# A change to a kernel

A Trainium2 kernel in Tile. Each change is traced through the code before it is run; then its result is given, and at the end why.

## The inputs

From the reference program:

~~~python
D_MODEL = 1024
BATCH = 1
SEQ = 256
DEPTH = 2
CTX_LEN = 256
GRID_W = 64
HEAD_DIM = 64
ATTN_WIDTH = D_MODEL // 2
SGU_WIDTH = D_MODEL // 4
FOURIER_WIDTH = D_MODEL // 4
MIX_WIDTH = ATTN_WIDTH + SGU_WIDTH + FOURIER_WIDTH
N_Q_HEADS = ATTN_WIDTH // HEAD_DIM
N_KV_HEADS = N_Q_HEADS // 4
KV_WIDTH = N_KV_HEADS * HEAD_DIM
SGU_HEAD_DIM = 64
N_SGU_HEADS = SGU_WIDTH // SGU_HEAD_DIM
FOURIER_GROUP_DIM = 64
N_FOURIER_GROUPS = FOURIER_WIDTH // FOURIER_GROUP_DIM
IN_WIDTH = ATTN_WIDTH + 2 * KV_WIDTH + 2 * SGU_WIDTH + FOURIER_WIDTH
Q_END = ATTN_WIDTH
K_END = Q_END + KV_WIDTH
V_END = K_END + KV_WIDTH
U_END = V_END + SGU_WIDTH
G_END = U_END + SGU_WIDTH
WINDOW = 128
BLOCK = 128
CHUNK = 128
D_FF = 4 * D_MODEL
ROPE_THETA = 10000.0
EPS = 1e-6
NEG_INF = -1e30
DEPTH_2 = 1
PLE_DIM = 256
LRU_WIDTH = D_MODEL
LRU_BLOCKS = 8
LRU_BLOCK = LRU_WIDTH // LRU_BLOCKS
CONV_WIDTH = 4
LRU_C = 8.0
LRU_A_MIN = 0.9
LRU_A_MAX = 0.999
GLA_HEADS = 4
GLA_RANK = 16
GLA_TAU = 16.0
def setup_inputs(seed=0):
    out = dict(first_inputs(seed))
    for name, value in second_inputs(seed + 1).items():
        if name != "x":
            out[name + "_2"] = value
    return out
def setup_inputs(seed=0):
    import zlib
    import numpy as np
    out = dict(_drawn_inputs(seed))
    spreads = {}
    factors = {'sink': 8.0,
     'b_sgu': 7.235,
     'g_sgu': 36.945,
     'ln2_g_2': 8.696,
     'ln2_b_2': 8.138,
     'w_ple_gate_2': 23.648,
     'b_ple_gate_2': 200.0,
     'p_2': 5.972,
     'w_ple_2': 5.931}
    for name, (base, spread) in spreads.items():
        noise = np.random.default_rng([zlib.crc32(name.encode()), seed]).standard_normal(out[name].shape)
        drawn = base * np.exp(spread * noise) if base else spread * noise
        out[name] = __import__('jax').numpy.asarray(drawn.astype(out[name].dtype))
    for name, factor in factors.items():
        out[name] = (out[name] * factor).astype(out[name].dtype)
    return out
~~~

## The kernel

This version passes the check below. Parts that the changes do not touch are left out, as marked.

~~~python
import math
from contextlib import ExitStack
import numpy as np
import concourse.bass as bass
import concourse.tile as tile
from concourse import mybir
from concourse._compat import with_exitstack
F32 = mybir.dt.float32
F32R = mybir.dt.float32r
U8 = mybir.dt.uint8
U32 = mybir.dt.uint32
I32 = mybir.dt.int32
AF = mybir.ActivationFunctionType
ALU = mybir.AluOpType
AX = mybir.AxisListType
PSUM = bass.MemoryType.PSUM
P = 128
D = 1024
S = 256
T = 512
KC = 8
NE = 32
CAP = 64
EPS = 1e-6
EPS5 = 1e-5
ALPHA = 2.0 ** 0.25
XS = (256, 512, 1)
CS = (0, 256, 0)
ORDER = ("kv small q a2 t2 a3 t2 a0 t2 a1 t2 t1 u t1 g t2 f dft sx fx sc fc m1x m2x m0x m1c m2c m0c ox oc",
         "small q kv a2 t2 a3 t2 t1 u t1 g t2 f dft sx fx m1x m2x m0x ox")
BIG = 16
LEVELS = (64, 32, 16, 8, 4, 2, 1)
PRM = {}
# ... lines 34 to 41 left out
NPRM = _off
def constants():
# ... lines 44 to 66 left out
    col = np.tile(np.arange(64), 4).astype(f)
# ... lines 68 to 91 left out
    out["iota"] = np.concatenate([np.tile(np.arange(S), (P, 1)), np.arange(P)[:, None]], 1).astype(f)
    return out
def cols(v):
    v = np.asarray(v)
    return v.reshape(-1, P).T
def kmajor(w, n):
    k, m = w.shape
    return np.ascontiguousarray(w.reshape(k // P, P, m // n, n).transpose(2, 1, 0, 3))
def layout(i):
    A = {}
# ... lines 102 to 106 left out
    def put(name, blocks):
        o, n = PRM[name]
        prm[:, o:o + n] = np.concatenate(blocks, 1)
# ... lines 110 to 134 left out
    A["b_sgu"] = i["b_sgu"]
    w2 = i["w_in_2"][0]
    sp = np.cumsum([0, 1024, 1024, 512, 512, 1024, 1024, 16, 1024, 1024])
    seg = [w2[:, sp[n]:sp[n + 1]] for n in range(9)]
    A["w_in2"] = np.concatenate([kmajor(seg[n], 256) for n in (2, 3, 0, 4, 1, 7, 8, 5)])
    A["w_glr"] = np.ascontiguousarray(seg[6].reshape(KC, P, 16).transpose(1, 0, 2))
# ... lines 141 to 156 left out
def bcast(ap, parts):
    return bass.AP(tensor=ap.tensor, offset=ap.offset, ap=[[0, parts]] + list(ap.ap))
class Emit:
    def __init__(self, tc, A, out, cap=CAP):
        self.tc, self.nc, self.A, self.out, self.cap = tc, tc.nc, A, out, cap
        self.flip = 0
    def run(self):
        with ExitStack() as top:
            tc = self.tc
            self.turn = 0
            self.w1 = self.ring(top, "w1", 4, "right")
            self.rings = [self.w1] * 4
            self.cst = top.enter_context(tc.tile_pool(name="cst", bufs=1, side="left"))
            with ExitStack() as sx:
                self.xp = sx.enter_context(tc.tile_pool(name="xp", bufs=1, side="left"))
                self.load_consts()
                with ExitStack() as s1:
                    self.tm = s1.enter_context(tc.tile_pool(name="tm1", bufs=2, side="left"))
                    self.c1 = s1.enter_context(tc.tile_pool(name="c1", bufs=1, side="left"))
                    self.yp = s1.enter_context(tc.tile_pool(name="yp", bufs=3, side="left"))
                    self.wh = s1.enter_context(tc.tile_pool(name="wh1", bufs=3, side="left"))
                    self.ps = s1.enter_context(tc.tile_pool(name="ps1", bufs=2, space=PSUM))
                    self.hp = s1.enter_context(tc.tile_pool(name="hp", bufs=2, side="left"))
                    self.block1()
                self.keep = top.enter_context(tc.tile_pool(name="keep", bufs=1, side="right"))
                self.h1 = self.keep.tile([P, 2, D], F32, name="h1")
                self.io = self.const("iota", [P, S + 1], pool=self.keep)
                self.bu = self.const("b_up", [P, 512], pool=self.keep)
                self.oh0 = self.keep.tile([P, 2, 64], F32, name="oh0")
                s2, s5 = ExitStack(), ExitStack()
                self.late = s2.enter_context(tc.tile_pool(name="late", bufs=1, side="right"))
                self.tm = s2.enter_context(tc.tile_pool(name="tm2", bufs=2, side="right"))
                self.pg = top.enter_context(tc.tile_pool(name="pg", bufs=2, space=PSUM))
                self.ps = s2.enter_context(tc.tile_pool(name="ps2", bufs=3, space=PSUM))
                self.wh = s5.enter_context(tc.tile_pool(name="wh2", bufs=3, side="right"))
                with ExitStack() as s3:
                    self.b2 = s3.enter_context(tc.tile_pool(name="b2", bufs=1, side="left"))
                    self.block2()
            self.w2 = self.ring(top, "w2", 9, "left")
            yp = s5.enter_context(tc.tile_pool(name="y2", bufs=1, side="right"))
            self.y2 = [yp.tile([P, KC, S], F32R, name="y" + e) for e in ("hi", "lo")]
# ... lines 198 to 200 left out
            s5.close()
            self.w3 = self.ring(top, "w3", 5, "left")
            self.tick(5)
            self.block2_end()
# ... lines 205 to 209 left out
    def ring(self, st, name, n, side):
        pool = st.enter_context(self.tc.tile_pool(name=name, bufs=n, side=side))
        return pool
    def const(self, name, shape, dt=F32, pool=None, q=None):
        t = (pool or self.cst).tile(shape, dt, name="c_" + name)
        (q or self.nc.scalar).dma_start(t, self.A[name])
        return t
    def load_consts(self):
        nc, A, cst = self.nc, self.A, self.cst
        self.xT = self.xp.tile([P, KC, T], F32, tag="x", name="xT")
# ... lines 220 to 222 left out
        self.ones = cst.tile([P, P], F32, name="ones")
        nc.vector.memset(self.ones, 1.0)
        self.nhalf = cst.tile([P, 1], F32, name="nhalf")
        nc.vector.memset(self.nhalf, -0.5)
        self.rk = cst.tile([P, 2, NE], F32, name="rk")
        self.G = cst.tile([P, 2, NE], F32, name="G")
        self.GT = cst.tile([NE, S], F32, name="GT")
        self.sp = cst.tile([P, 8], F32, name="sp")
        self.cnt = cst.tile([1, 1], I32, name="cnt")
        self.cum = cst.tile([P, NE], F32, name="cum")
        self.ex = cst.tile([P, NE], F32, name="ex")
        self.num = cst.tile([P, NE], F32, name="num")
        self.perm = cst.tile([P, NE], F32, name="perm")
        self.pi = cst.tile([1, NE], I32, name="pi")
    def block1(self):
        nc, A = self.nc, self.A
        def load(st):
            nc.sync.dma_start(self.xT[:, :, st[0]:st[1]], A["xt"][:, :, st[0]:st[1]])
        def normed(st):
            self.xsum(st)
            R = self.spread(self.rs(self.xs[st[2]], 1.0 / D, EPS))
            x = self.ytile("xn")
            for k in range(KC):
                nc.vector.tensor_mul(x[:, k, :], self.xT[:, k, st[0]:st[1]], R[:, :S])
            return x
# ... lines 248 to 264 left out
    def pr(self, name, n=None, l=0):
        o, w = PRM[name]
        n = n or w
        return self.prm[:, o + l * n:o + l * n + n]
    def mm(self, out, lhsT, rhs, start=True, stop=True):
        self.nc.tensor.matmul(out, lhsT, rhs, start=start, stop=stop)
    def tr(self, out, in_):
        k = in_.shape[0]
        self.nc.tensor.transpose(out, in_, self.ident[:k, :k])
    def add(self, out, a, b):
        self.flip ^= 1
        (self.nc.vector if self.flip else self.nc.gpsimd).tensor_add(out, a, b)
    def bank(self, tag="mm", bufs=None, shape=(P, 512)):
        return self.ps.tile(list(shape), F32, tag=tag, name=tag, bufs=bufs)
    def aux(self):
        return self.bank("aux", 3)
    def gbank(self):
        return self.pg.tile([P, 512], F32, tag="g", name="g")
    def slot(self, pool=None):
        if pool is None:
            pool = self.rings[self.turn % len(self.rings)]
            self.turn += 1
        return pool.tile([P, 2048], F32, tag="raw", name="raw")
    def load(self, src, pool=None):
        raw = self.slot(pool)
        dst = raw
        if len(src.shape) == 3:
            dst = raw.rearrange("p (a b) -> p a b", a=src.shape[1])
        self.nc.sync.dma_start(dst, src)
        return raw
    def weight(self, src, cut):
        raw = self.load(src).rearrange("p (k n) -> p k n", n=src.shape[2])
        k, n = src.shape[1:]
        out = []
        for j in range(2):
            r = raw[:, j * k // 2:(j + 1) * k // 2, :] if cut == 0 else raw[:, :, j * n // 2:(j + 1) * n // 2]
            shape = [P] + list(r.shape[1:])
            hi = self.wh.tile(shape, F32R, tag="whi", name="whi")
            lo = self.wh.tile(shape, F32R, tag="wlo", name="wlo")
# ... lines 304 to 307 left out
    def split(self, f, hi, lo):
        self.nc.scalar.activation(hi, f, AF.Copy)
        self.nc.gpsimd.tensor_sub(lo, f, hi.bitcast(F32))
    def gemm_t(self, out, w, m, h, c0, c1, ks=range(KC), first=True, last=True):
        (wh, wl), (hh, hl) = w, h
        ks = list(ks)
        for i, k in enumerate(ks):
            a, b = wh[:, i, m * P:m * P + P], wl[:, i, m * P:m * P + P]
            self.mm(out, a, hh[:, k, c0:c1], first and i == 0, False)
            self.mm(out, a, hl[:, k, c0:c1], False, False)
            self.mm(out, b, hh[:, k, c0:c1], False, last and i == len(ks) - 1)
    def gemm_2(self, outs, w, h, c0, c1):
        for k in range(KC):
            for p, (wh, wl) in zip(outs, w):
                self.mm(p, wh[:, k, :], h[0][:, k, c0:c1], k == 0, False)
                self.mm(p, wh[:, k, :], h[1][:, k, c0:c1], False, False)
                self.mm(p, wl[:, k, :], h[0][:, k, c0:c1], False, k == KC - 1)
    def gemm_r(self, out, w, h, t0):
        hh, hl = h
        nk = w[0][0].shape[1]
        for j in range(2):
            wh, wl = w[j]
            for i in range(nk):
                k = j * nk + i
                a, b = hh[:, k, t0:t0 + P], hl[:, k, t0:t0 + P]
                self.mm(out, a, wh[:, i, :], k == 0, False)
                self.mm(out, a, wl[:, i, :], False, False)
                self.mm(out, b, wh[:, i, :], False, k == 2 * nk - 1)
    def htiles(self, n=T):
        hi = self.hp.tile([P, KC, n], F32R, tag="H", name="hhi")
        lo = self.hp.tile([P, KC, n], F32R, tag="H", name="hlo")
        return hi, lo
    def ytile(self, name):
        return self.yp.tile([P, KC, S], F32, tag="Y", name=name)
    def cols(self, sums, n=S):
        nt = n // P
        pa = self.aux()
        for q, parts in enumerate(sums):
            for t in range(nt):
                for j, s in enumerate(parts):
                    self.mm(pa[:, q * nt + t:q * nt + t + 1], s[:, t * P:t * P + P], self.ones[:, 0:1], j == 0,
                            j == len(parts) - 1)
        return pa[:, 0:nt * len(sums)]
    def rs(self, src, scale, eps):
        r = self.tm.tile([P, 4], F32, tag="r", name="r", bufs=6)[:, :src.shape[1]]
        self.nc.vector.tensor_scalar(r, src, scale, eps, op0=ALU.mult, op1=ALU.add)
        self.nc.gpsimd.tensor_tensor(r, r, self.nhalf.to_broadcast(list(r.shape)), op=ALU.pow)
        return r
    def rstd(self, parts, n, scale, eps):
        return self.spread(self.rs(self.cols([parts], n), scale, eps))
    def spread(self, r, pb=None):
        if pb is None:
            pb = self.aux()
        for t in range(r.shape[1]):
            self.tr(pb[:, t * P:t * P + P], r[:, t:t + 1].to_broadcast([P, P]))
        return pb
    def square(self, acc, src, n=2):
        nc = self.nc
        k = len(acc)
        if k < n:
            s = self.tm.tile([P, S], F32, tag="acc", name="sacc", bufs=4)
# ... lines 369 to 371 left out
        q = self.tm.tile([P, S], F32, tag="sq", name="sq", bufs=3)
# ... lines 373 to 376 left out
    def xsum(self, st):
        acc = []
        for k in range(KC):
            self.square(acc, self.xT[:, k, st[0]:st[1]])
        self.nc.vector.tensor_copy(self.xs[st[2]], self.cols([acc[:2]]))
    def pre(self, l, n, st, h, R, ks=range(KC)):
# ... lines 383 to 386 left out
        for k in ks:
            t = self.tm.tile([P, S], F32, tag="nf", name="nf")
# ... lines 389 to 393 left out
            if k % 2:
                f = self.tm.tile([P, S], F32, tag="nt", name="f")
# ... lines 396 to 399 left out
    def affine(self, l, n, st, h, x):
        nc = self.nc
        c0, c1, r = st
        g, sh = self.der[l][:, n], self.mod[l][:, 24 * n:24 * n + 8]
        for k in range(KC):
            a, b, hi = g[:, k, r:r + 1], sh[:, k, r:r + 1], h[0][:, k, c0:c1]
            f = self.tm.tile([P, S], F32, tag="nf", name="f")
            nc.scalar.activation(hi, x[:, k, :], AF.Identity, scale=a, bias=b)
            nc.vector.tensor_scalar(f, x[:, k, :], a, b, op0=ALU.mult, op1=ALU.add)
            (nc.gpsimd if k % 2 else nc.vector).tensor_sub(h[1][:, k, c0:c1], f, hi.bitcast(F32))
    def feed(self, sums, l, n, st, k, y, src, more=True):
# ... lines 411 to 414 left out
        if first:
            sums += [self.tm.tile([P, S], F32, tag="acc", name="sum%d" % i, bufs=4) for i in range(3 if more else 1)]
        q = [s if first else self.tm.tile([P, S], F32, tag="sq", name="sq", bufs=3) for s in sums]
# ... lines 418 to 425 left out
    def chain(self, st, y, sums, h=None, nxt=None):
        nc = self.nc
        c0, c1, r = st
        c = self.tm.tile([P, 3, 2], F32, tag="c", name="c")[:, :len(sums)]
# ... lines 430 to 432 left out
        if nxt:
            v = self.tm.tile([P, 2], F32, tag="r", name="v", bufs=6)
# ... lines 435 to 440 left out
        for k in range(KC):
            t = self.tm.tile([P, S], F32, tag="nt", name="nt")
# ... lines 443 to 447 left out
    def ada_setup(self):
        nc, cst = self.nc, self.c1
        sg = cst.tile([P, KC, 2], F32, name="sg")
        nc.scalar.activation(sg, self.cc, AF.Sigmoid)
        self.sil = cst.tile([P, KC, 32], F32, name="sil")
        nc.vector.memset(self.sil, 0.0)
        nc.vector.tensor_mul(self.sil[:, :, 0:2], self.cc, sg)
        self.mod = [cst.tile([P, 48, 2], F32, name="mod%d" % l) for l in range(2)]
        self.xs = [cst.tile([P, 2], F32, name="xs%d" % r) for r in range(2)]
        self.der = [cst.tile([P, 4, KC, 2], F32, name="der%d" % l) for l in range(2)]
    def ada(self, l, *gs):
        nc = self.nc
        for g in gs:
# ... lines 461 to 468 left out
            ev = self.tm.tile([P, T], F32, tag="ev", name="adev", bufs=1)
# ... lines 470 to 481 left out
    def tick(self, n=1):
        for _ in range(n):
            next(self.todo, None)
    def ada_fin(self, l, n):
        nc = self.nc
        name, sec = (("g_pre_mix", 1), ("g_pre_ff", 4), ("g_post_mix", 2), ("g_post_ff", 5))[n]
        gb = self.pr(name, 8, l)[:, :, None].to_broadcast([P, KC, 2])
        nc.vector.scalar_tensor_tensor(self.der[l][:, n], self.mod[l][:, 8 * sec:8 * sec + 8, :],
                                       1.0 if n < 2 else 0.0, gb, op0=ALU.add, op1=ALU.mult)
    def layer(self, l, streams, wkv=None):
        tc, nc, A, h = self.tc, self.nc, self.A, self.h
        with tc.tile_pool(name="mx%d" % l, bufs=1, side="left") as mx:
            m = {}
            for st in streams:
                m[st[2]] = self.ytile("mT")
            self.mixers(l, mx, h, m, wkv, ORDER[l])
        self.ff(l, streams)
    def mixers(self, l, mx, h, m, wkv, order):
# ... lines 500 to 502 left out
        qT = mx.tile([P, 4, T], F32, name="qT")
        kT = mx.tile([P, T], F32, name="kT")
        vt = mx.tile([P, 4, P], F32, name="vt")
        uT = mx.tile([P, 2, T], F32, name="uT")
        gt = mx.tile([P, 4, 256], F32, name="gt")
        ft = mx.tile([P, 4, 256], F32, name="ft")
        sk = mx.tile([P, 8], F32, name="sk")
        am = mx.tile([P, 896], F32, name="am")
        def small():
            nc.sync.dma_start(sk, bcast(A["sink"][l], P))
            nc.sync.dma_start(am, A["amask"])
        tick = self.tick
        def rope(dst):
            pr = self.aux()
            self.mm(pr[:, :256], self.rotT, dst)
            t1 = self.tm.tile([P, S], F32, tag="nt", name="rt")
            t2 = self.tm.tile([P, S], F32, tag="nf", name="rt2")
            nc.gpsimd.tensor_mul(t1, dst, self.rope[:, 0, :])
            nc.vector.tensor_mul(t2, pr[:, :256], self.rope[:, 1, :])
            nc.gpsimd.tensor_add(dst, t1, t2)
        def kv():
            w = wkv or self.weight(A["w_in"][l, 0], 1)
            vT = self.tm.tile([P, T], F32, tag="ev", name="vT", bufs=1)
# ... lines 526 to 550 left out
        def u():
            w = self.weight(A["w_in"][l, 3], 1)
            for j in range(2):
                p = self.bank()[:, :T - c0]
                self.gemm_t(p, w[j], 0, h, c0, T)
                nc.scalar.activation(uT[:, j, c0:T], p, AF.Gelu_apprx_tanh)
        def g():
            w = self.weight(A["w_in"][l, 4], 0)
            for t in range(c0 // P, 4):
                p = self.bank()[:, :256]
                self.gemm_r(p, w, h, t * P)
                nc.scalar.activation(gt[:, t, :], p, AF.Gelu_apprx_tanh)
        def f():
            w = self.weight(A["w_in"][l, 5], 0)
            for t in range(c0 // P, 4):
                p = self.bank()[:, :256]
                self.gemm_r(p, w, h, t * P)
                nc.vector.tensor_copy(ft[:, t, :], p)
        def dft():
            s = self.slot()
            nc.sync.dma_start(s[:, 0:1280], A["dft"])
            nc.sync.dma_start(s[:, 1280:1792].rearrange("p (h q) -> p h q", h=4), A["w_sgu"][l])
            for hd in range(4):
                q = hd % 2
                nc.sync.dma_start(s[64 * q:64 * q + 64, 1792 + P * (hd // 2):1920 + P * (hd // 2)],
                                  bcast(A["b_sgu"][l, hd], 64))
            self.dft = s
        def fourier(st):
            s = self.dft
            self.fourier(st, ft, s[:, 0:1024].rearrange("p (t n) -> p t n", t=2),
                         s[:, 1024:1280].rearrange("p (t n) -> p t n", t=2), m[st[2]])
        def sgu(st):
            s = self.dft
            self.sgu(mx, st, gt, uT, s[:, 1280:1792].rearrange("p (h q) -> p h q", h=4),
                     s[:, 1792:2048].rearrange("p (h q) -> p h q", h=2), self.pr("g_sgu", 2, l), m[st[2]])
        def out(st):
            y, sums = self.ytile("yT"), []
            for c in range(4):
                w = self.weight(A["w_out"][l, c], 1)
                for j in range(2):
                    p = self.bank()[:, :S]
                    self.gemm_t(p, w[j], 0, h, st[0], st[1])
                    self.feed(sums, l, 2, st, 2 * c + j, y, p)
            self.chain(st, y, sums, h, (l, 1))
# ... lines 595 to 607 left out
    def attend(self, mx, t, qT, kT, vt, sk, am, m):
# ... lines 609 to 613 left out
        for g in range(4):
# ... lines 615 to 617 left out
            s = mx.tile([P, 2, 512], F32, tag="s", name="s", bufs=2)
            z = mx.tile([P, 16], F32, tag="z", name="z", bufs=2)
# ... lines 620 to 639 left out
            if g % 2 == 0:
                pT = mx.tile([P, 8, 2, P], F32, tag="pT", name="pT", bufs=2)
# ... lines 642 to 660 left out
    def sgu(self, mx, st, gt, uT, ws, bs, gs, mT):
# ... lines 662 to 664 left out
        z = mx.tile([P, 8], F32, name="gst", tag="gst", bufs=2)
        for t in range(2):
            sq = self.tm.tile([P, 256], F32, tag="nf", name="gsq")
# ... lines 668 to 673 left out
        for hp in range(2):
# ... lines 675 to 679 left out
            tmp = self.tm.tile([P, S], F32, tag="nt", name="st")
# ... lines 681 to 684 left out
    def fourier(self, st, ft, dft_s, dft_c, mT):
        nc = self.nc
        for c in range(2):
            p = self.bank()
            for t in range(2):
                self.mm(p, ft[:, st[0] // P + t, c * P:c * P + P], dft_s[:, t, :], t == 0, t == 1)
            a = self.tm.tile([P, T], F32, tag="ev", name="fa", bufs=1)
            nc.scalar.activation(a, p, AF.Copy)
            p2 = self.bank()[:, :S]
            self.mm(p2, dft_c[:, 0, :], a[:, 0:256], True, False)
            self.mm(p2, dft_c[:, 1, :], a[:, 256:512], False, True)
            nc.vector.tensor_copy(mT[:, 6 + c, :], p2)
    def merge(self, l, mT, st, h, a, b):
        nc = self.nc
        gm = self.pr("g_mix", 8, l)
        c0, c1, _ = st
        acc = []
        for k in range(a, b):
            self.square(acc, mT[:, k, :])
        R = self.rstd(acc[:2], S, 1.0 / ((b - a) * P), EPS)
        for k in range(a, b):
            f = self.tm.tile([P, S], F32, tag="nf", name="nf")
            nc.vector.scalar_tensor_tensor(f, mT[:, k, :], gm[:, k:k + 1], R[:, 0:S], op0=ALU.mult, op1=ALU.mult)
            self.split(f, h[0][:, k, c0:c1], h[1][:, k, c0:c1])
    def ff(self, l, streams):
        tc, nc, A, h = self.tc, self.nc, self.A, self.h
        NG = 8
        both = len(streams) == 2
        lo, hi = (0, T) if both else (256, T)
        with tc.tile_pool(name="ffp%d" % l, bufs=2, side="left") as fp:
            at = {}
            def atile(g):
                if g not in at:
                    at[g] = (fp.tile([P, 4, T], F32R, tag="ah", name="ah"),
                             fp.tile([P, 4, T], F32R, tag="al", name="al"))
                return at[g]
            def up(g, c0, c1):
                ah, al = atile(g)
                n = c1 - c0
                for c in range(2):
# ... lines 725 to 728 left out
                    for j in range(2):
# ... lines 730 to 735 left out
                        r = fp.tile([P, T], F32, tag="rl", name="rl")[:, :n]
                        f = fp.tile([P, T], F32, tag="rf", name="rf")[:, :n]
# ... lines 738 to 786 left out
    def block2(self):
        tc, nc, A, bp = self.tc, self.nc, self.A, self.b2
        sm = self.const("smask", [P, 2, S], pool=bp)
        wg = self.const("w_glr", [P, KC, 16], pool=bp)
        gw = bp.tile([16, 512], F32, tag="E", name="gw")
        nc.scalar.dma_start(gw, A["gla_w"])
        x = self.xT[:, :, 256:512]
        def b4(name, bufs=1):
            return bp.tile([P, 4, S], F32, tag=name, name=name, bufs=bufs)
# ... lines 796 to 803 left out
        for k in range(KC):
            self.mm(pg[:16, :S], wg[:, k, :], x[:, k, :], k == 0, k == KC - 1)
        gl = self.tm.tile([16, S], F32, tag="nt", name="gl")
        nc.scalar.activation(gl, pg[:16, :S], AF.Copy)
# ... lines 808 to 813 left out
        xc = self.xp.tile([P, KC, S], F32, tag="x", name="xc")
        ya = self.ya = self.late.tile([P, KC, S], F32, name="ya")
# ... lines 816 to 830 left out
        lw = bp.tile([P, 2, 8, P], F32, tag="b8", name="lw", bufs=2)
        nc.scalar.dma_start(lw, A["lru_w"])
        cw, cb = self.pr("conv_w"), self.pr("conv_b")
        def conv(m, p):
            xp = bp.tile([P, S + 4], F32, tag="xp", name="xp", bufs=2)
            nc.gpsimd.memset(xp[:, 0:4], 0.0)
            nc.scalar.activation(xp[:, 4:], p, AF.Copy)
            o = xc[:, m, :]
            nc.vector.tensor_scalar(o, xp[:, 1:1 + S], cw[:, m:m + 1], cb[:, m:m + 1], op0=ALU.mult, op1=ALU.add)
            for j in range(1, 4):
                nc.vector.scalar_tensor_tensor(o, xp[:, 1 + j:1 + j + S], cw[:, 8 * j + m:8 * j + m + 1], o,
                                               op0=ALU.mult, op1=ALU.add)
        proj(conv, 4)
        self.lru(b4, lw, xc, ya)
        v = bp.tile([P, 2, D], F32, tag="b8", name="v", bufs=2)
# ... lines 846 to 868 left out
    def block2_gates(self):
        nc, ya, o = self.nc, self.ya, self.o
        def times(y, f):
            def evac(m, p):
                t = self.tm.tile([P, S], F32, tag="nt", name="tt")
                nc.scalar.activation(t, p, f)
                nc.vector.tensor_mul(y[:, m, :], y[:, m, :], t)
            return evac
        def step(evac):
            for c in range(4):
                self.proj(lambda m, p: evac(2 * c + m, p), 1)
                self.tick()
# ... lines 881 to 884 left out
        def silu(m, p):
            t = self.tm.tile([P, S], F32, tag="nt", name="sg")
            nc.scalar.activation(t, p, AF.Sigmoid)
            u = self.tm.tile([P, S], F32, tag="nf", name="su")
            nc.vector.tensor_mul(u, p, t)
            nc.gpsimd.tensor_mul(u, o[:, m, :], u)
            nc.vector.tensor_add(u, ya[:, m, :], u)
            self.split(u, yh[:, m, :], yl[:, m, :])
        step(silu)
        t = self.tm.tile([1, 4], F32, tag="r", name="ex", bufs=6)
        nc.scalar.activation(t[:, 0:1], self.ident[0:1, 0:1], AF.Exp)
    def ahead(self):
        w1, w2, w3, w4 = (lambda: self.w1), (lambda: self.w2), (lambda: self.w3), (lambda: self.w4)
        pools = iter([w2] * 9 + [w1] * 4 + [w3] * 5 + [w4] * 2 + [w2] * 4)
        self.W = {0: ([], []), 1: ([], [])}
        for _ in range(7):
            yield
        for e in range(2):
            for k in range(KC):
                self.W[e][0].append(self.up_chunk(NE - 1 - e, k, next(pools)()))
                yield
            for c in range(4):
                self.W[e][1].append(self.dn_chunk(NE - 1 - e, c, next(pools)()))
                yield
    def hsplit(self, name):
        return tuple(self.late.tile([P, KC, S], F32R, tag="H", name=name + e, bufs=2) for e in ("hi", "lo"))
    def block2_out(self):
        nc, A = self.nc, self.A
        yh, yl = self.y2
        xt = self.h1
        for nh in range(2):
            pt = [self.bank(), self.bank()]
            for kh in range(2):
                w = self.weight(A["w_out2"][kh, nh], 0)
                if nh == 1 and kh == 1:
                    self.tick(4)
                for t in range(2):
                    for j in range(2):
                        for i in range(2):
                            k = 4 * kh + 2 * j + i
                            a, b = yh[:, k, t * P:t * P + P], yl[:, k, t * P:t * P + P]
                            self.mm(pt[t], a, w[j][0][:, i, :], k == 0, False)
                            self.mm(pt[t], a, w[j][1][:, i, :], False, False)
                            self.mm(pt[t], b, w[j][0][:, i, :], False, k == KC - 1)
            for t in range(2):
                d = xt[:, t, 512 * nh:512 * nh + 512]
                nc.vector.scalar_tensor_tensor(d, d, ALPHA, pt[t], op0=ALU.mult, op1=ALU.add)
    def block2_end(self):
        nc, lp, xt = self.nc, self.late, self.h1
        hT = lp.tile([P, KC, S], F32, tag="H", name="h1T", bufs=2)
# ... lines 935 to 937 left out
        g, be = self.pr("ln1_g"), self.pr("ln1_b")
# ... lines 939 to 953 left out
    def norm_tok(self, out, src):
        nc = self.nc
        z = self.tm.tile([P, 16], F32, tag="bn", name="bn", bufs=2)
        for j in range(2):
            nc.vector.bn_stats(z[:, 6 * j:6 * j + 6], src[:, 512 * j:512 * j + 512])
        mv = z[:, 12:14]
        nc.vector.bn_aggr(mv, z[:, 0:12].rearrange("p (a b) -> p a b", b=6))
        r = z[:, 14:15]
        nc.vector.tensor_scalar(r, mv[:, 1:2], EPS5, None, op0=ALU.add)
        nc.gpsimd.tensor_tensor(r, r, self.nhalf, op=ALU.pow)
        nc.vector.tensor_scalar(out, src, mv[:, 0:1], r, op0=ALU.subtract, op1=ALU.mult)
    def gla(self, b4, q, k, b64, b128, v):
        nc, bp = self.nc, self.b2
        gf = bp.tile([P, len(LEVELS), P], F32, tag="K", name="gf", bufs=4)
        nc.scalar.dma_start(gf, self.A["gmask"])
        gm = bp.tile([P, len(LEVELS), P], U8, name="gm")
        nc.gpsimd.tensor_copy(gm, gf)
        S0 = [bp.tile([P, 4, P], F32, name="S%d" % t) for t in range(2)]
        S1 = bp.tile([P, 4, P], F32, name="S10")
        def scores(out, a, b, tj, ti):
            for hd in range(4):
                self.mm(out[:, hd * P:hd * P + P], a[:, hd, tj * P:tj * P + P], b[:, hd, ti * P:ti * P + P])
# ... lines 976 to 981 left out
        QK = [(b4("K", 4), b4("K", 4)) for _ in range(2)]
        for n, L in enumerate((128,) + LEVELS):
# ... lines 984 to 997 left out
            Q, K = QK[n % 2]
# ... lines 999 to 1015 left out
        o = self.o = self.late.tile([P, KC, S], F32, name="o")
# ... lines 1017 to 1029 left out
        for hp in range(2):
            R = self.rstd([acc[:, 2 * hp:2 * hp + 2, :].rearrange("p a b -> p (a b)")], 512, 1.0 / 256, EPS5)
# ... lines 1032 to 1062 left out
    def decay(self):
        nc = self.nc
        lam = self.pr("lam")
        z = self.tm.tile([P, 64], F32, tag="ev", name="lam", bufs=1)
        e, w, w2, s, mn = (z[:, 8 * i:8 * i + 8] for i in range(5))
        nc.scalar.activation(e, lam, AF.Abs)
        nc.scalar.activation(e, e, AF.Exp, scale=-1.0)
        nc.vector.tensor_scalar(w, e, 2.0, None, op0=ALU.add)
        nc.vector.reciprocal(w, w)
        nc.vector.tensor_mul(w, w, e)
        nc.vector.tensor_mul(w2, w, w)
        nc.vector.tensor_scalar(s, w2, 1.0 / 19, 1.0 / 17, op0=ALU.mult, op1=ALU.add)
        for m in (15, 13, 11, 9, 7, 5, 3, 1):
            nc.vector.tensor_mul(s, s, w2)
            nc.vector.tensor_scalar(s, s, 1.0 / m, None, op0=ALU.add)
        nc.vector.tensor_mul(s, s, w)
        nc.vector.tensor_scalar(mn, lam, 0.0, 8.0, op0=ALU.min, op1=ALU.mult)
        nc.vector.scalar_tensor_tensor(self.sp, s, 16.0, mn, op0=ALU.mult, op1=ALU.subtract)
    def router(self, bp, hT):
# ... lines 1082 to 1084 left out
        io = bp.tile([P, NE], F32, name="iorev")
        nc.vector.tensor_scalar(io, self.io[:, 0:NE], -1.0, float(NE - 1), op0=ALU.mult, op1=ALU.add)
        br = bp.tile([P, NE], F32, name="brow")
        nc.scalar.dma_start(br, bcast(A["b_router"][0], P))
        lg = bp.tile([P, 2, NE], F32, name="lg")
        ix = bp.tile([P, 2, 8], U32, name="ix")
        xf = bp.tile([P, 2, 8], F32, name="xf")
        M = bp.tile([P, 2, NE], F32, name="M")
        m8 = self.m8 = self.keep.tile([P, 2, 8], F32, name="m8")
        oh = self.oh = self.keep.tile([P, 2, 4, NE], F32, name="ohr")
# ... lines 1095 to 1122 left out
    def gates(self, mp, pt):
        nc, m8, oh, G = self.nc, self.m8, self.oh, self.G
        g4 = mp.tile([P, 2, 8], F32, tag="g4", name="g4", bufs=1)
# ... lines 1126 to 1135 left out
    def order(self, mp):
        nc, rk, G, num, perm, io = self.nc, self.rk, self.G, self.num, self.perm, self.io
        z = mp.tile([P, 512], F32, tag="gc", name="oz", bufs=1)
        u = mp.tile([P, 512], F32, tag="uc", name="ou", bufs=1).bitcast(U32)
        both, tmp = (z[:, 160 * i:160 * i + 160].rearrange("p (a e) -> p a e", e=NE) for i in range(2))
        at, n, c8, val = z[:, 320:352], z[:, 352:384], z[:, 384:392], z[:, 392:402].rearrange("p (a b) -> p a b", b=5)
# ... lines 1142 to 1171 left out
    def up_chunk(self, e, k, pool=None):
        return self.load(self.A["w_up"][e][k * P:k * P + P, :], pool)
    def dn_chunk(self, e, c, pool=None):
        return self.load(self.A["w_down"][e][2 * c * P:2 * c * P + 2 * P, :].rearrange("(i p) d -> p i d", p=P), pool)
    def start(self, sel):
        pu = [self.gbank() for g in range(2)]
        for g in range(2):
            for h in range(2):
                self.mm(pu[g][64 * h:64 * h + self.cap, :], sel(2 * g + h).to_broadcast([P, self.cap]), self.bu, True, False)
        return pu
    def moe(self, st):
        tc, nc, A, C = self.tc, self.nc, self.A, self.cap
        mp = st.enter_context(tc.tile_pool(name="moe", bufs=2, side="right"))
        mc = st.enter_context(tc.tile_pool(name="moec", bufs=1, side="right"))
        pa = st.enter_context(tc.tile_pool(name="pacc", bufs=1, space=PSUM))
        ps = st.enter_context(tc.tile_pool(name="pmoe", bufs=2, space=PSUM))
        self.ps = ps
        self.tm = mp
        w1, w2, w3, w4 = self.w1, self.w2, self.w3, self.w4
        self.rings, self.turn = [w2] * 5 + [w1] * 4 + [w3] * 5 + [w4] * 2 + [w2] * 4, 0
        def aux():
            return ps.tile([P, 512], F32, tag="aux", name="aux", bufs=2)
        io, bu = self.io, self.bu
        W = {e: (up.__getitem__, dn.__getitem__) for e, (up, dn) in self.W.items()}
        acc = [[pa.tile([P, 512], F32, name="acc%d%d" % (t, hh)) for hh in range(2)] for t in range(2)]
        g1, b1 = self.pr("ln1_g"), self.pr("ln1_b")
        rows = self.const("rows", [40, P], pool=mc)
        def row(i, h):
            p = aux()
            for k in range(4):
                j = 8 * i + 4 * h + k
                self.mm(p[:, k * P:k * P + P], self.ident[:40, j:j + 1].to_broadcast([40, P]), rows)
            return p
        def gather(rk, n, out):
            w = n * C
            oh = mp.tile([P, 2, 4 * C], F32, tag="oh", name="oh", bufs=1)[:, :, :w]
# ... lines 1208 to 1211 left out
            xg = mp.tile([P, KC, 256], F32, tag="xg", name="xg")[:, :, :w]
            out.append(xg)
            for k in range(0, KC, 2):
                p = aux()
                for j in range(2):
                    for t in range(2):
                        self.mm(p[:, j * w:j * w + w], self.h1[:, t, (k + j) * P:(k + j) * P + P], oh[:, t, :],
                                t == 0, t == 1)
                a, b = slice(k, k + 1), slice(k + 1, k + 2)
                nc.scalar.activation(xg[:, k, :], p[:, 0:w], AF.Identity, scale=g1[:, a], bias=b1[:, a])
                nc.vector.tensor_scalar(xg[:, k + 1, :], p[:, w:2 * w], g1[:, b], b1[:, b], op0=ALU.mult, op1=ALU.add)
                yield
        def gathered(rk, n):
            out = []
            for _ in gather(rk, n, out):
                pass
            return out[0]
        def block(sets, W, sel, first=False, last=False, out=None, mid=None):
            up, dn = W
            gTs, aTs = [], []
            for rk, G, xg, o in sets:
                pu = sel if type(sel) is list else self.start(sel)
                for k in range(KC):
                    wk = up(k)
                    for g in range(2):
                        for h in range(2):
                            self.mm(pu[g][64 * h:64 * h + C, :], xg[:, k, o:o + C],
                                    wk[:, g * D + h * 512:g * D + h * 512 + 512], False, k == KC - 1)
                go = mp.tile([P, 2, 2, 64], F32, tag="go", name="go", bufs=1)
                pg = aux()
                if C < 64:
                    nc.gpsimd.memset(go, 0.0)
                for t in range(2):
                    nc.vector.tensor_scalar(go[:, t, :, :C], io[:, None, 0:C].to_broadcast([P, 2, C]),
                                            rk[:, t, :], G[:, t, :], op0=ALU.is_equal, op1=ALU.mult)
                    self.tr(pg[:, t * P:t * P + P], go[:, t].rearrange("p a b -> p (a b)"))
                gT = mp.tile([P, S], F32, tag="gT", name="gT")
                nc.scalar.activation(gT, pg[:, 0:S], AF.Copy)
                gTs.append(gT)
                gc = mp.tile([P, 512], F32, tag="gc", name="gc", bufs=1)
                sg = mp.tile([P, 512], F32, tag="sg", name="sg", bufs=1)
                uc = mp.tile([P, 512], F32, tag="uc", name="uc", bufs=1)
                if C < 64:
                    for z in (gc, uc):
                        nc.gpsimd.memset(z, 0.0)
                for h in range(2) if C < 64 else (0,):
                    sl = slice(64 * h, 64 * h + C) if C < 64 else slice(0, P)
                    nc.vector.tensor_scalar(gc[sl], pu[0][sl, :], 7.0, None, op0=ALU.min)
                    nc.vector.tensor_scalar(uc[sl], pu[1][sl, :], 7.0, -7.0, op0=ALU.min, op1=ALU.max)
                nc.scalar.activation(sg, gc, AF.Sigmoid, scale=1.702)
                nc.vector.scalar_tensor_tensor(uc, uc, 1.0, gc, op0=ALU.add, op1=ALU.mult)
                nc.vector.tensor_mul(uc, uc, sg)
                if mid:
                    mid()
                p = aux()
                for c in range(4):
                    self.tr(p[:, c * P:c * P + P], uc[:, c * P:c * P + P])
                aT = mp.tile([P, 4, 2, 64], F32, tag=("aT", "gc")[len(aTs)], name="aT", bufs=1)
                nc.scalar.activation(aT.rearrange("p c h s -> p (c h s)"), p, AF.Copy)
                aTs.append(aT)
            pds = [aux() for _ in sets]
            for k in range(KC):
                wk = dn(k // 2) if k % 2 == 0 else wk
                for aT, pd in zip(aTs, pds):
                    for h in range(2):
                        self.mm(pd[64 * h:64 * h + 64, :], aT[:, k % 4, k // 4, :],
                                wk[:, (k % 2) * D + 512 * h:(k % 2) * D + 512 * h + 512], k == 0, k == KC - 1)
            for gT, pd in zip(gTs, pds):
                y = mp.tile([P, 512], F32, tag="sg", name="y", bufs=1)
                nc.vector.tensor_copy(y, pd)
                for t in range(2):
                    po = acc[t]
                    if out is not None:
                        po = [self.gbank() for h in range(2)]
                    for h in range(2):
                        self.mm(po[h], gT[64 * h:64 * h + 64, t * P:t * P + P], y[64 * h:64 * h + 64, :], first, last)
                        if out is not None:
                            d = out[:, t, 512 * h:512 * h + 512]
                            nc.vector.tensor_add(d, d, po[h])
        def ahead(e):
            ev = nc.values_load(self.pi[0:1, e:e + 1], engines=[mybir.EngineType.SP], min_val=0, max_val=NE - 1)
            up, dn = [self.up_chunk(ev, k) for k in range(KC)], [self.dn_chunk(ev, c) for c in range(4)]
            W[e] = up.__getitem__, dn.__getitem__
        def rest():
            num = mc.tile([P, 4], F32, name="num")
            ctr, ei, exi, off = (num[:, i:i + 1] for i in range(4))
            w, b = mc.tile([P, NE], F32, name="wsel"), mc.tile([P, NE], F32, name="bsel")
            rg = mc.tile([P, 2, 2], F32, name="rg")
            sel = mc.tile([P, 4], F32, name="sel")
            idx = mc.tile([1, 1], I32, name="idx")
            nc.vector.memset(ctr, 0.0)
            exm = mc.tile([P, NE], F32, name="exm")
            nc.vector.tensor_copy(exm, self.ex)
            nc.vector.tensor_scalar(exm[:, BIG:BIG + 1], exm[:, BIG:BIG + 1], -1.0, None, op0=ALU.add)
            def pick(out, src):
                nc.vector.tensor_mul(b, src, w)
                nc.vector.tensor_reduce(out, b, axis=AX.X, op=ALU.add)
            def item():
                nc.vector.tensor_scalar(b, self.ex, ctr, None, op0=ALU.is_gt)
                nc.vector.scalar_tensor_tensor(w, self.cum, ctr, b, op0=ALU.is_gt, op1=ALU.subtract)
                pick(ei, self.perm)
                nc.vector.tensor_copy(idx, ei[0:1, :])
                pick(exi, exm)
                nc.vector.tensor_sub(off, ctr, exi)
                nc.vector.tensor_scalar(off, off, 1.0, float(C), op0=ALU.add, op1=ALU.mult)
                for t in range(2):
                    pick(rg[:, 0, t:t + 1], self.rk[:, t, :])
                    pick(rg[:, 1, t:t + 1], self.G[:, t, :])
                nc.vector.tensor_scalar(rg[:, 0, :], rg[:, 0, :], off, None, op0=ALU.subtract)
                for q in range(4):
                    nc.vector.tensor_scalar(sel[:, q:q + 1], ei, float(NE * q), io[:, S:S + 1], op0=ALU.add,
                                            op1=ALU.is_equal)
            item()
            num_items = nc.values_load(self.cnt[0:1, 0:1], min_val=0, max_val=4 * S // (C + 1))
            with tc.For_i(0, num_items, 1):
                ev = nc.values_load(idx[0:1, 0:1], engines=[mybir.EngineType.SP], min_val=0, max_val=NE - 1)
                rk = rg[:, 0, :, None]
                block([(rk, rg[:, 1, :, None], gathered(rk, 1), 0)], (lambda k: self.up_chunk(ev, k, w2), lambda c: self.dn_chunk(ev, c, w2)),
                      lambda q: sel[:, q:q + 1], True, True, x2)
                nc.vector.tensor_scalar(ctr, ctr, 1.0, None, op0=ALU.add)
                item()
        def tail():
            wl, pt = self.slot(), self.slot()[:, 0:2 * S].rearrange("p (k s) -> p k s", k=2)
            nc.sync.dma_start(wl, A["w_ple"].rearrange("p a b -> p (a b)"))
            nc.sync.dma_start(pt, A["p_t"])
            r0, r1, pw = (self.slot(w3) for _ in range(3))
            x2 = self.slot(w4).rearrange("p (t d) -> p t d", t=2)
            nc.sync.dma_start(r1[:NE, 0:D], A["b_down"])
            nc.sync.dma_start(r1[0:1, D:2 * D], A["rows"][32:40, :].rearrange("(o a) b -> o (a b)", o=1))
            pw = pw.rearrange("p (t d) -> p t d", t=2)
            self.rings = [w2] * 9 + [w1] * 4 + [w3] * 2 + [w4]
            yield
            for h in range(2):
                s = slice(512 * h, 512 * h + 512)
                for i in range(2):
                    p = row(i, h)
                    for t in range(2):
                        if i == 0:
                            nc.vector.scalar_tensor_tensor(x2[:, t, s], self.h1[:, t, s], ALPHA, p, op0=ALU.mult, op1=ALU.mult)
                        else:
                            nc.vector.scalar_tensor_tensor(x2[:, t, s], p, ALPHA, x2[:, t, s], op0=ALU.mult, op1=ALU.add)
            for t in range(2):
                for h in range(2):
                    self.mm(acc[t][h], self.GT[:, t * P:t * P + P], r1[:NE, 512 * h:512 * h + 512], False, False)
            for t in range(2):
                for h in range(2):
                    p = aux()
                    for k in range(2):
                        self.mm(p, pt[:, k, t * P:t * P + P], wl[:, k * D + 512 * h:k * D + 512 * h + 512], k == 0, k == 1)
                    nc.scalar.activation(pw[:, t, 512 * h:512 * h + 512], p, AF.Copy)
            rw = (r0[:, 0:D], r0[:, D:2 * D])
            for i in range(2):
                for h in range(2):
                    nc.scalar.activation(rw[i][:, 512 * h:512 * h + 512], row(2 + i, h), AF.Copy)
            yield rw, r1[0:1, D:2 * D], pw, x2
        p = aux()
        for t in range(2):
            for h in range(2):
                self.mm(p[64 * h:64 * h + 64, :], self.oh0[:, t, :], self.h1[:, t, 512 * h:512 * h + 512], t == 0, t == 1)
        r = mp.tile([P, 512], F32, tag="sg", name="r", bufs=1)
        nc.scalar.activation(r[:, 0:256], p[:, 0:256], AF.Copy)
        nc.vector.tensor_copy(r[:, 256:512], p[:, 256:512])
        p = aux()
        for c in range(4):
            self.tr(p[:, c * P:c * P + P], r[:, c * P:c * P + P])
        xg = mp.tile([P, KC, 256], F32, tag="xg", name="xg")[:, :, :C]
        for k in range(KC):
            i = P * (k % 4) + 64 * (k // 4)
            a = slice(k, k + 1)
            if k % 2:
                nc.vector.tensor_scalar(xg[:, k, :], p[:, i:i + C], g1[:, a], b1[:, a], op0=ALU.mult, op1=ALU.add)
            else:
                nc.scalar.activation(xg[:, k, :], p[:, i:i + C], AF.Identity, scale=g1[:, a], bias=b1[:, a])
        self.gates(mp, aux())
        self.order(mp)
        sp = mc.tile([P, 4, NE], F32, name="sp")
        for q in range(4):
            nc.vector.tensor_scalar(sp[:, q, :], self.perm, float(NE * q), io[:, S:S + 1], op0=ALU.add, op1=ALU.is_equal)
        rb = mc.tile([P, 2, 1], F32, name="rb")
        nc.vector.tensor_scalar(rb, self.rk[:, :, BIG:BIG + 1], -float(C), None, op0=ALU.add)
        nx, e0 = [], 0
        for e in range(NE):
            sets = [(self.rk[:, :, e:e + 1], self.G[:, :, e:e + 1], xg, (e - e0) * C)]
            if e == BIG:
                sets.append((rb, sets[0][1], xb, 0))
            if e == 0:
                more = gather(self.rk[:, :, 1:4], 3, nx)
            elif e % 4 == 1 and e + 3 < NE:
                more = gather(self.rk[:, :, e + 3:e + 7], 4, nx)
            steps = 4 if e == 0 else (0, 2, 1, 1)[e % 4]
            def mid():
                for _ in range(steps):
                    next(more, None)
            block(sets, W.pop(e), (lambda q: sp[:, q, e:e + 1]) if e else self.pu, e == 0, e == NE - 1, mid=mid)
            if e == 0 or e % 4 == 3 and e + 1 < NE:
                xg, e0 = nx[0], e + 1
                nx = []
            if e == 0:
                self.tick(4)
            elif e < NE - 1:
                ahead(e + 1)
            if e == NE - 2:
                wg = [[self.slot() for nh in range(2)] for kh in range(2)]
                for kh in range(2):
                    for nh in range(2):
                        nc.sync.dma_start(wg[kh][nh], A["w_gate"][kh, nh].rearrange("p a b -> p (a b)"))
            if e == BIG - 1:
                xb = gathered(rb, 1)
            if e == NE - 4:
                last = tail()
                next(last)
            elif e == NE - 3:
                rw, bg, pw, x2 = next(last)
        rest()
        pz = [[self.gbank() for h in range(2)], [aux() for h in range(2)]]
        hT = [mp.tile([P, KC, 256], F32, tag="xg", name="h2T")[:, :, 0:P] for t in range(2)]
        for h in range(2):
            self.mm(pz[0][h], self.ones[0:1, :], bg[:, 512 * h:512 * h + 512], True, False)
        for t in range(2):
            n = x2[:, t, :]
            for h in range(2):
                s = slice(512 * h, 512 * h + 512)
                nc.vector.tensor_add(n[:, s], n[:, s], acc[t][h])
            self.norm_tok(n, n)
        for t in range(2):
            n = x2[:, t, :]
            for c in range(2):
                p = pa.tile([P, 512], F32, name="acc%d%d" % (t, c))
                for b in range(4):
                    self.tr(p[:, b * P:b * P + P], n[:, (4 * c + b) * P:(4 * c + b) * P + P])
                for b in range(4):
                    k = 4 * c + b
                    nc.scalar.activation(hT[t][:, k, :], p[:, b * P:b * P + P], AF.Identity,
                                         scale=self.pr("ln2_g")[:, k:k + 1], bias=self.pr("ln2_b")[:, k:k + 1])
            nc.gpsimd.tensor_mul(n, n, rw[0])
            nc.gpsimd.tensor_add(n, n, rw[1])
        for h in range(2):
            self.mm(pz[1][h], self.ones[0:1, :], bg[:, 512 * h:512 * h + 512], True, False)
        for t in range(2):
            for h in range(2):
                p = pz[t][h]
                for k in range(KC):
                    self.mm(p, hT[t][:, k, :], wg[k // 4][h][:, (k % 4) * 512:(k % 4) * 512 + 512], False, k == KC - 1)
                s = slice(512 * h, 512 * h + 512)
                z = mp.tile([P, 512], F32, tag=("sg", "uc")[h], name="z", bufs=1)
                nc.scalar.activation(z, p, AF.Sigmoid)
                nc.vector.tensor_mul(z, z, pw[:, t, s])
                nc.vector.tensor_add(z, z, x2[:, t, s])
                nc.sync.dma_start(self.out[t * P:t * P + P, s], z)
def kernel(**inputs):
    import concourse.bacc as _bacc
    from concourse.bass_utils import run_bass_kernel_spmd as _run
    arrays = layout({k: np.asarray(v) for k, v in inputs.items()})
    nc = _bacc.Bacc("TRN2", target_bir_lowering=False, num_devices=1)
    A = {n: nc.dram_tensor(n, a.shape, mybir.dt.from_np(a.dtype), kind="ExternalInput").ap() for n, a in arrays.items()}
    out = nc.dram_tensor("out", (S, D), F32, kind="ExternalOutput").ap()
    with tile.TileContext(nc) as tc:
        Emit(tc, A, out).run()
    r = _run(nc, [arrays], core_ids=[0])
    return r.results[0]["out"].reshape(1, S, D)
~~~

## The check

Each version is built for the chip and then run in the instruction-level simulator with its race detector on. The run must end, and the outputs must be finite and agree with the reference within bounds. A version can fail by a data race, a semaphore race, a deadlock, NaN or inf, wrong values, a read of memory that it has not written, or a refusal by the build. The simulator fills memory that was never written with NaN and refuses most reads of bytes that still belong to an earlier tile. Tile gives a tile its slot at its first write; tiles of one tag take their slots in the order in which the code first writes them, while other ready work may be reordered; a deadlock over slots is found when the kernel is built.

## Change 1, to the kernel above

~~~diff
--- before.py
+++ after.py
@@ -1411,7 +1411,7 @@
             elif e < NE - 1:
                 ahead(e + 1)
             if e == NE - 2:
-                wg = [[self.slot() for nh in range(2)] for kh in range(2)]
+                wg = [[self.slot((w2, w2, w1, w1)[2 * kh + nh]) for nh in range(2)] for kh in range(2)]
                 for kh in range(2):
                     for nh in range(2):
                         nc.sync.dma_start(wg[kh][nh], A["w_gate"][kh, nh].rearrange("p a b -> p (a b)"))
~~~

### Trace

1. Diff, one hunk. In `moe`, at `e == NE - 2`, the four `wg` tiles no longer come from `self.slot()` but from `self.slot((w2, w2, w1, w1)[2 * kh + nh])`. Touched: tag `raw` in pools `w2` (9 slots) and `w1` (4); `w3` loses a tile; `self.turn` stops advancing there. Shapes [P, 2048] and the DMA lines are unchanged.

2. Names and indices. `w1, w2, w3, w4 = self.w1, ...` stands at the top of `moe`. The index 2*kh+nh runs 0,1,2,3, so wg[0][0] and wg[0][1] go to `w2`, wg[1][0] and wg[1][1] to `w1`. `slot(pool)` skips the turn when a pool is given. Does any later call depend on the turn? At e=31 `elif e < NE - 1` is false, and `rest` passes `w2` explicitly, so none does.

3. Old turn values. `ahead(2)` to `ahead(29)` take 28*12 = 336 slots; 336 mod 20 = 16, so `wl, pt` take two from `w2`, turn 338. `tail` then installs a 16-entry list; 338 mod 16 = 2. `ahead(30)`: seven `w2` (up 0..6), four `w1` (up 7, dn 0..2), one `w3` (dn 3). `ahead(31)` starts at 350 mod 16 = 14: `w3` (up 0), `w4` (up 1), nine `w2` (up 2..7, dn 0..2), `w1` (dn 3). Turn 362, index 10: the old wg took w1, w1, w1, w3.

4. The `w1` pair. The four `w1` slots held expert 30's up 7, dn 0, dn 1, dn 2; expert 31's dn 3 needs one. The two wg tiles need two more, all released by `block` at e=30, emitted earlier. This use is smaller than before by one and is closed by that block's matmuls.

5. The `w2` pair. `ahead(31)` fills all nine `w2` slots, so wg[0][0] and wg[0][1] need slots that expert 31 gives up, first up 2 and up 3. Those readers are emitted after the wg loads. Does this form a cycle? `block` at e=31 needs `W.pop(31)`, whose twelve loads are coded before the wg loads, within both the tag order and the sync queue's code order. It reads no wg: its operands include xg, go, rk, G, the weights and acc. So PE can finish k=2 and k=3 with the wg writes pending; slots are given at first write, and other ready work may go ahead of them. No sync DMA printed after wg serves block 31. The wait resolves before the loop of `rest`.

6. The loop. `rest` loads `self.up_chunk(ev, k, w2)` eight times and `self.dn_chunk(ev, c, w2)` four times per trip. wg[0][0] and wg[0][1] stay live until `wg[k // 4][h]` after the loop. Do seven remaining slots suffice? First trip: up 0..6 take seven; up 7 waits for the k=0 matmuls, which need only up 0. dn 0..3 take slots freed by up 1..4. Each chunk is read by its own k (dn by two k), so one slot would already move. A middle or last trip is the same static body; nothing in it reads wg.

7. Would slots be handed out strictly in rotation, so that a loop tile had to wait for wg's slot? That would hang, since wg is read only after the loop. Compare the `w3` history: r0, r1, pw live to the end (`rw`, `bg`, `pw` are read after `rest`), then dn 3 of expert 30, up 0 of expert 31, and formerly wg[1][1], the sixth tile in five slots. Under rotation it would need r0's slot, freed only after the loop, with its write coded before the loop. That version passes; likely a free slot is taken in whatever order it was released. The two held `w2` slots would then be skipped.

8. Overwriting. Could a loop load land on wg, or wg on unread expert 31 data? Tile's release of a tile depends on all its accessors, and the wg accessors include the last matmuls. Distinct tiles in flight have their own waits on full DMA completion, as the Trainium skill on DMA requires (only the full 16 means landed). No race follows.

9. Values. Each `wg[kh][nh]` still receives `A["w_gate"][kh, nh]` and is read as `wg[k // 4][h]`: k 0..3 from kh=0, k 4..7 from kh=1. The pool changes no bytes of the result. Space is unchanged: no pool grows. The creation of `w4` is in left-out lines and is untouched.

10. Weighing. No fault is found. The riskiest access is the pair of wg tiles held in `w2` across `For_i`, where twelve loads share seven slots; the in-order reads `wk = up(k)` and `wk = dn(k // 2) if k % 2 == 0 else wk` close it, with wg's own slot wait closed by block 31. The forecast is a pass, the residue being slot handling across the loop.

Verdict before the run: it passes the check (chance of passing: 85 in 100).

### Result

The version deadlocked.

~~~text
DeadlockException: Deadlock detected!
Tile raw_16613 (needed by I-16553, BassTileLoopBlock from kernel.py::1326) is waiting for a slot of tag 'raw' (without tag= or offset=, a tile's tag is its name) of pool 'w2' (bufs=9); only 2 of that tag's slots are held (by raw_16415, raw_16416), but this control-flow block can't start until as many are free as its body uses.
If the tiles on a line above must be live at the same time, raise bufs= for their tag or give some of them another tag.
  line 1468, in kernel: with tile.TileContext(nc) as tc:
~~~

## Trying a fix

The message says the loop block at line 1326 needs slots of tag 'raw' in 'w2' (bufs=9), and that 2 are held, by raw_16415 and raw_16416. The loop in `rest` writes eight `self.up_chunk(ev, k, w2)` and four `self.dn_chunk(ev, c, w2)` tiles, enough to use all nine slots, and a block starts only when as many are free as its body uses. The edited `wg` line puts wg[0][0] and wg[0][1] in `w2`; `wg[k // 4][h]` reads them after the loop. Seven free slots never become nine. Step 6 counted the flow inside a trip, not this entry condition. The repair tried here keeps `w2` free of tiles that outlive the loop. `w1` has four slots and no use inside it; `w3` would undo the change's relief.

~~~diff
--- before.py
+++ after.py
@@ -1412,5 +1412,5 @@
                 ahead(e + 1)
             if e == NE - 2:
-                wg = [[self.slot((w2, w2, w1, w1)[2 * kh + nh]) for nh in range(2)] for kh in range(2)]
+                wg = [[self.slot(w1) for nh in range(2)] for kh in range(2)]
                 for kh in range(2):
                     for nh in range(2):
~~~

With all four `wg` tiles in `w1`, nothing printed holds a `w2` slot across the loop. The new risk is the count in `w1`: expert 31's dn 3 and four wg tiles want five places in four slots, so the last wg load waits for block 31. That block reads no wg and precedes the loop, so the wait ends. The w2 pair waited on block 31 likewise and did get slots. Space and values are unchanged; a pass is likely. Chance of passing: 90 in 100.

The patched version passed the check.

The run confirms that the loop block gets its `w2` slots once no wg tile stands there; the patched version was not run on a chip. The patch cures the fault for the check. It gives up the `w2` half of the change's split: by the count, the last wg load now waits for block 31's reads of dn 3.

## Why change 1 failed

The deciding rule is the message's own: a loop body is one control-flow block and can't start until as many slots are free as its body uses. Twelve slots can never be free at once among nine, yet the passing version builds, so the body counts as using at most nine slots. The deadlock with two held shows that it uses more than seven. The wg slots are freed only by readers behind the loop, which closes the cycle. Before the change the turn gave w1, w1, w1, w3, outside the loop's pool.

On a chip. The build stops while the instructions are being ordered, so no program exists and nothing reaches a chip.

The trace in hindsight. Step 6 is false: "Do seven remaining slots suffice? First trip: up 0..6 take seven; up 7 waits for the k=0 matmuls" and "one slot would already move". It assumed that it is enough for tiles inside the loop body to wait for slots one by one, as in unrolled code, and left out the entry condition.

The printed code gave the counts: nine slots in `w2`, twelve loads per trip, and two tiles written before the loop and read after it.

Step 7 argued only that held slots are skipped. That may be true, but it does not answer how many must be free at entry. Its detail about r0 is false: slots go by first write, `r1` is written before expert 30's dn 3, and `pw` and `r0` are first written after it. Under rotation the sixth tile would thus need the slot of `r1`, which is also read after the loop as `bg`; but those reads need no wg, so that wait would end and the pass does not rule rotation out. Step 10 rests on step 6 and falls with it.

The recount of step 3 holds: turn 362, index 10 of the 16-entry list. Steps 4, 5 and 9 stand for what they claim. The patched version leans on the same kind of wait as step 5, now for one slot of `w1`.

To carry over. When a change moves a tile that is written before a control-flow block such as `For_i`, and read only after it, to a pool and tag that the block's body also uses, subtract the held slots from `bufs`. Compare the rest with the number of slots of that tag that the whole body uses, which is at most `bufs` even when the body writes more tiles, and not with what one step of it needs.
